# A change to a kernel

A Trainium2 kernel in Tile. Each change is traced through the code before it is run; then its result is given, and at the end why.

## The inputs

From the reference program:

~~~python
D_MODEL = 1024
BATCH = 1
SEQ = 2048
DEPTH = 1
GRID_W = 64
CTX_LEN = 256
MLA_HEADS = 8
MLA_Q_RANK = 256
MLA_KV_RANK = 256
MLA_NOPE = 64
MLA_ROPE = 32
MLA_V = 64
MLA_SCALE = (MLA_NOPE + MLA_ROPE) ** -0.5
Q_BLOCK = 128
RET_HEADS = 4
RET_DK = 128
RET_DV = 128
RET_CHUNK = 128
D_FF = 2816
CONV_WIDTH = 3
ROPE_BASE = 10000.0
EPS = 1e-6
MLA_WIDTH = MLA_HEADS * MLA_V
RET_WIDTH = RET_HEADS * RET_DV
MIX_WIDTH = MLA_WIDTH + RET_WIDTH
IN_SIZES = (MLA_Q_RANK, MLA_KV_RANK, MLA_ROPE, RET_HEADS * RET_DK, RET_HEADS * RET_DK, RET_WIDTH, RET_WIDTH)
IN_SPLITS = tuple(int(v) for v in np.cumsum(IN_SIZES)[:-1])
IN_COLS = int(sum(IN_SIZES))
kernel_name = 'hybrid_mla_retention_dit_block'
_drawn_inputs = setup_inputs
def setup_inputs(seed: int = 0) -> dict:
    key = jax.random.key(seed)
    ks = jax.random.split(key, 21)
    nrm = lambda k, shape, scale: jax.random.normal(k, shape, jnp.float32) * scale
    h = jnp.arange(RET_HEADS, dtype=jnp.float32)
    decay_init = jnp.log(-jnp.log(1.0 - 2.0 ** (-5.0 - h)))
    return {
        'x': nrm(ks[0], (BATCH, SEQ, D_MODEL), 1.0),
        'c': nrm(ks[1], (BATCH, D_MODEL), 1.0),
        'ctx': nrm(ks[2], (BATCH, CTX_LEN, D_MODEL), 1.0),
        'c_ctx': nrm(ks[3], (D_MODEL,), 1.0),
        'w_ada': nrm(ks[4], (DEPTH, D_MODEL, 6 * D_MODEL), 0.5 * D_MODEL ** -0.5),
        'b_ada': nrm(ks[5], (DEPTH, 6 * D_MODEL), 0.02),
        'g_norm1': 1.0 + nrm(ks[6], (DEPTH, D_MODEL), 0.02),
        'w_in': nrm(ks[7], (DEPTH, D_MODEL, IN_COLS), D_MODEL ** -0.5),
        'g_q': 1.0 + nrm(ks[8], (DEPTH, MLA_Q_RANK), 0.02),
        'w_uq': nrm(ks[9], (DEPTH, MLA_Q_RANK, MLA_HEADS * (MLA_NOPE + MLA_ROPE)), MLA_Q_RANK ** -0.5),
        'g_kv': 1.0 + nrm(ks[10], (DEPTH, MLA_KV_RANK), 0.02),
        'w_ukv': nrm(ks[11], (DEPTH, MLA_KV_RANK, MLA_HEADS * (MLA_NOPE + MLA_V)), MLA_KV_RANK ** -0.5),
        'ret_decay': decay_init[None, None, :] + nrm(ks[12], (DEPTH, 2, RET_HEADS), 0.05),
        'g_ret': 1.0 + nrm(ks[13], (DEPTH, RET_WIDTH), 0.02),
        'w_out': nrm(ks[14], (DEPTH, MIX_WIDTH, D_MODEL), MIX_WIDTH ** -0.5),
        'g_norm2': 1.0 + nrm(ks[15], (DEPTH, D_MODEL), 0.02),
        'w_up': nrm(ks[16], (DEPTH, D_MODEL, 2 * D_FF), D_MODEL ** -0.5),
        'conv_w': nrm(ks[17], (DEPTH, CONV_WIDTH, 2 * D_FF), CONV_WIDTH ** -0.5),
        'conv_b': nrm(ks[18], (DEPTH, 2 * D_FF), 0.02),
        'w_down': nrm(ks[19], (DEPTH, D_FF, D_MODEL), D_FF ** -0.5),
        'g_final': 1.0 + nrm(ks[20], (D_MODEL,), 0.02),
    }
def setup_inputs(seed=0):
    import zlib
    import numpy as np
    out = dict(_drawn_inputs(seed))
    spreads = {}
    factors = {'ctx': 3.08,
     'c_ctx': 2.945,
     'g_norm1': 8.0,
     'g_q': 8.0,
     'w_uq': 3.984,
     'g_kv': 8.0,
     'g_ret': 8.0,
     'g_norm2': 8.0,
     'conv_b': 8.0,
     'g_final': 2.947}
    for name, (base, spread) in spreads.items():
        noise = np.random.default_rng([zlib.crc32(name.encode()), seed]).standard_normal(out[name].shape)
        drawn = base * np.exp(spread * noise) if base else spread * noise
        out[name] = __import__('jax').numpy.asarray(drawn.astype(out[name].dtype))
    for name, factor in factors.items():
        out[name] = (out[name] * factor).astype(out[name].dtype)
    return out
~~~

## The kernel

This version passes the check below. Parts that the changes do not touch are left out, as marked.

~~~python
from contextlib import ExitStack
import numpy as np
import concourse.bass as bass
import concourse.tile as tile
from concourse import mybir
from concourse._compat import with_exitstack
F32 = mybir.dt.float32
F32R = mybir.dt.float32r
BF16 = mybir.dt.bfloat16
AF = mybir.ActivationFunctionType
ALU = mybir.AluOpType
AX = mybir.AxisListType
PSUM = bass.MemoryType.PSUM
DRAM = bass.MemoryType.DRAM
P = 128
S = 2048
L = 256
D = 1024
KT = D // P
NT = S // P
NC = L // P
NK = S + L
NKT = NK // P
H = 8
RH = 4
FF = 2816
NF = FF // P
# ... lines 28 to 32 left out
def hybrid_block(ctx: ExitStack, tc: tile.TileContext, x, xT, c, cx, c_ctx, w_ada1, b_ada1, w_ada2, b_ada2, g_norm1,
                 w_mla, w_ret, g_q, w_uq, g_kv, w_ukv, ret_decay, g_ret, w_out, g_norm2, w_up,
# ... lines 35 to 37 left out
    def tpool(**kw):
        if kw.get("space") is not DRAM:
            kw["reuse_waits"] = "tile"
        return tc.tile_pool(**kw)
    const = ctx.enter_context(tpool(name="const", bufs=1))
    small = ctx.enter_context(tpool(name="small", bufs=3))
    dram = ctx.enter_context(tpool(name="dram", bufs=1, space=DRAM))
    def f32(ap):
        return ap.bitcast(F32)
    def dma(o, i):
        nc.sync.dma_start(out=f32(o) if o.dtype == F32R else o, in_=f32(i) if i.dtype == F32R else i)
    def store(o, i):
        act.dma_start(out=f32(o) if o.dtype == F32R else o, in_=f32(i) if i.dtype == F32R else i)
# ... lines 51 to 74 left out
    hT_d = [dt_([P, KT, P], f"hT_d{i}") if i < NT else dt_([P, 2, KT, P], f"hT_d{i}", F32R) for i in range(NT + NC)]
    BLK = [(i * 512, min(512, NK - i * 512)) for i in range(5)]
    qn_d = [[dt_([512, 512], f"qn_d{a}_{b}", F32R) for b in range(4)] for a in range(2)]
    qp_d = [[dt_([256, 512], f"qp_d{a}_{b}", F32R) for b in range(4)] for a in range(2)]
    kn_d = [[dt_([512, n], f"kn_d{a}_{b}", F32R) for b, (_, n) in enumerate(BLK)] for a in range(2)]
    kp_d = [dt_([P, n], f"kp_d{b}", F32R) for b, (_, n) in enumerate(BLK)]
    v_d = [dt_([H, P, n // P, P], f"v_d{b}", F32R) for b, (_, n) in enumerate(BLK)]
    mod_d = dt_([4, D], "mod_d")
    qb_d = [dt_([P, RH, P], f"qb_d{i}") for i in range(NT)]
    kvb_d = [dt_([P, RH, P], f"kvb_d{i}") for i in range(NT)]
    y_d = [dt_([P, 2, RH * P], f"y_d{i}") for i in range(NT)]
    sb0_d = dt_([P, RH, P], "sb0_d")
    ri_d = dt_([H, NT, P], "ri_d")
    oT_d = [dt_([P, S], f"oT_d{t}") for t in range(4)]
    oR_d = dt_([4, P, S], "oR_d")
    xn_d = [dt_([P, D], f"xn_d{i}") for i in range(NT)]
    CHK = [(0, 640, 0), (640, 640, 638), (1280, 768, 1276)]
    CNX = 768
    WSET = (("A1", "A2"), ("S3", "G2"), ("S1", "S4"), ("S2",))
    upw_d = [[dt_([P, len(ks), 2, 512], f"upw_d{f}_{n}", F32R) for n, ks in enumerate(WSET)] for f in range(NF)]
    wo_d = [dt_([P, 2, 2, 512], f"wo_d{t}", F32R) for t in range(KT)]
    dwn_d = [dt_([P, 2, 2, 512], f"dwn_d{f}", F32R) for f in range(NF)]
    h2_d, t_d = [[dt_([P, KT, n + 4], f"{k}_d{c_}") for c_, (_, n, _) in enumerate(CHK)] for k in ("h2", "t")]
    cvp = ctx.enter_context(tpool(name="cvp", bufs=1))
# ... lines 99 to 102 left out
    wmm = wmx.enter_context(tpool(name="wm", bufs=1))
    with ExitStack() as rf:
        wr = {}
        wr[0] = [wmm.tile([P, KT, MW], F32R, name=f"wr0_{a}", tag=f"wm{a}")[:, :, 0:512] for a in range(2)]
        def open_w(j):
            p_ = rf.enter_context(tpool(name=f"wr{j}", bufs=1))
# ... lines 109 to 114 left out
        wp = rf.enter_context(tpool(name="rfw", bufs=1))
# ... lines 116 to 119 left out
        hTp = rf.enter_context(tpool(name="hTp", bufs=3))
        open_w(1)
        xtp = rf.enter_context(tpool(name="xtp", bufs=2))
# ... lines 123 to 141 left out
        def prep(ti):
            xc, rB = ready.pop(ti)
            hs = []
            for b in range(2):
# ... lines 146 to 153 left out
                store(hT_d[ti][:, bs, :], xc[:, bs, :])
                hs.append(hT)
            return hs
        def kv_state(first, kvs):
            for n, kv in enumerate(kvs):
                w = RH // len(kvs)
                for a, d in enumerate((sf, sb0)):
# ... lines 161 to 175 left out
        trp = rf.enter_context(tpool(name="rft", bufs=2, space=PSUM))
        with tpool(name="ada", bufs=1) as ap_, tpool(name="adap", bufs=1, space=PSUM) as pp:
# ... lines 178 to 181 left out
            th = ap_.tile([P, 2, KT], F32, name="th")
            act.activation(th, cv, AF.Tanh, scale=0.5)
            dve.scalar_tensor_tensor(out=sc_, in0=th, scalar=1.0, in1=cv, op0=ALU.add, op1=ALU.mult)
# ... lines 185 to 205 left out
            store(lg.rearrange("p a b -> p (a b)"), bcast(ret_decay))
# ... lines 207 to 214 left out
            po = {(i, j): pp.tile([P, 512], F32, name=f"po{i}{j}") for i in range(NC) for j in (1, 2)}
            pr = {}
            def gemv(b, q):
                if q == 0:
                    pr[b] = pp.tile([P, 512], F32, name="pr", bufs=2)
# ... lines 220 to 227 left out
                for n, (s_, w_) in enumerate(ops):
# ... lines 229 to 231 left out
            def columns(b):
                ts = slice(2 * b, 2 * b + 2)
                rows = ap_.tile([5, 512], F32, name="rows")
                store(rows[4:5, :], b_ada1[b:b + 1, :])
                act.copy(rows[0:4, :], pr.pop(b)[0:4, :])
# ... lines 237 to 274 left out
            for i in range(NC):
                store(hT_d[NT + i], hx[:, :, :, i * P:(i + 1) * P])
# ... lines 277 to 280 left out
                for n in range(2):
                    kv = pp.tile([P, 2, 2, P], F32, name="kv", tag="pr", bufs=2)
                    for h in range(2):
                        kv_mm(kv[:, h], kr, vz, 2 * n + h)
                    kvs.append(kv)
                kv_state(i == 0, kvs)
            store(sb0_d, sb0)
        modp = rf.enter_context(tpool(name="modp", bufs=1))
        open_w(3)
        stp = rf.enter_context(tpool(name="stp", bufs=3))
        wk = rf.enter_context(tpool(name="rf", bufs=1))
        pp = rf.enter_context(tpool(name="rfp", bufs=2, space=PSUM))
# ... lines 293 to 309 left out
        def project(hT, j):
            o = pp.tile([P, 512], F32, name="pj", bufs=3)
# ... lines 312 to 315 left out
        def mod_units(mp):
            for g in range(8):
                cs = slice(g * 512, (g + 1) * 512)
                acg = mp.tile([P, 512], F32, name="acg")
                for t in range(KT):
# ... lines 321 to 327 left out
                    yield
# ... lines 329 to 338 left out
                store(mod_d[g // 2:g // 2 + 1, (g % 2) * 512:(g % 2 + 1) * 512], bg)
# ... lines 340 to 355 left out
        def queries(ti, qr):
# ... lines 357 to 363 left out
            store(qb_d[ti].rearrange("p a b -> p (a b)"), qb)
# ... lines 365 to 381 left out
        def states(kr, vz):
            kvp = pp.tile([P, RH, 2, P], F32, name="kv", bufs=1)
# ... lines 384 to 390 left out
        def scores(qT, kT):
            at = trp.tile([P, 512], F32, name="tr")
            for h in range(RH):
                hs = slice(h * P, (h + 1) * P)
                pe.matmul(at[:, hs], lhsT=kT[:, hs], rhs=qT[:, hs], start=True, stop=True)
            ad = wk.tile([P, RH * P], F32, name="ad")
            dve.tensor_tensor(out=ad, in0=at, in1=dmat.rearrange("p a b -> p (a b)"), op=ALU.mult)
            return ad
        for ti in range(NT):
            hT = nxt
            if ti + 1 < NT:
# ... lines 402 to 404 left out
            if ti + 1 < NT:
# ... lines 406 to 434 left out
            store(kvb_d[ti], kvb)
            if ti + 1 < NT:
                qT, qf = queries(ti, qr)
                ad = scores(qT, kT)
            yp = pp.tile([P, 512], F32, name="yp", bufs=1)
# ... lines 440 to 445 left out
            store(y_d[ti][:, 0, :], yy)
            for h in range(RH if ti + 1 < NT else 0):
# ... lines 448 to 452 left out
            store(y_d[ti][:, 1, :], tg)
    raw = ctx.enter_context(tpool(name="raw", bufs=2, side="right"))
    def slot(tag):
        if tag in ("dst", "th2"):
            return w1.tile([P, D], F32, name=tag)
        return raw.tile([P, D], F32, name=tag, bufs=2 if tag == "ust" else 1)
    WO_ORDER = (4, 5, 6, 7, 0, 1, 2, 3)
    kqx = ExitStack()
    kq = kqx.enter_context(tpool(name="kq", bufs=1, side="right"))
    kp = kq.tile([P, NK], F32R, name="kp")
    ka_first = kq.tile([P, NK], F32R, name="ka_first")
# ... lines 464 to 477 left out
    with tpool(name="mpw", bufs=1) as wmp, tpool(name="mp", bufs=2) as wk, \
            tpool(name="mpp", bufs=2, space=PSUM) as pp:
        groups = [[NT, NT + 1]] + [list(range(a, b)) for a, b in ((0, 4), (4, 8), (8, 12), (12, 14), (14, 16))]
        fetched = {}
        HENG = dve, pool
        def fetch_h(ti):
            hT = wk.tile([P, 2, KT, P], F32R, name="hT")
            tb = None
            if ti >= NT:
# ... lines 487 to 495 left out
        flat = [(g, gi, ti) for g in groups for gi, ti in enumerate(g)]
        fetch_h(flat[0][2])
        wq = [wmp.tile([P, 2, D], F32R, name=f"wq{a}") for a in range(2)]
        wkv = [wmp.tile([P, 2, D], F32R, name=f"wkv{a}") for a in range(2)]
        for w, src in ((wkv, w_ukv), (wq, w_uq)):
# ... lines 501 to 507 left out
        def front(ti):
            hT, tb = fetched.pop(ti)
            pm = pp.tile([P, 2, 512], F32, name="pm")
# ... lines 511 to 515 left out
        def mid(ti, pm, tb, gi, cT, kp4):
# ... lines 517 to 526 left out
            ro = kp4[:, gi]
            if tb is not None:
# ... lines 529 to 535 left out
                pool.tensor_tensor(out=ro, in0=t1.rearrange("p a b -> p (a b)").unsqueeze(1).broadcast_to([P, 4, 32]),
                                   in1=t2.rearrange("p a b c -> p (a b c)").unsqueeze(1).broadcast_to([P, 4, 32]),
                                   op=ALU.add)
            else:
                for b in range(4):
                    dve.tensor_copy(ro[:, b, :].rearrange("p (a b) -> p a b", a=2), kpe)
            return cn
        def back(cn, gi, cT):
            ps = pp.tile([P, 512], F32, name="tr")
# ... lines 545 to 548 left out
        def group_units(g, cT, kp4):
            n = len(g) * P
            t0 = g[0] * P
            lat = g[0] < NT
            tail = g[-1] == NT - 1
            banks, bufs = [], []
            def bank():
                if not tail:
                    return pp.tile([P, 512], F32, name="pj")
                if not banks:
                    pm = pp.tile([P, 2, 512], F32, name="pm")
                    banks.extend([pm[:, 0, :], pm[:, 1, :]])
                return banks.pop(0)
            ps = pp.tile([P, 512], F32, name="tr")
# ... lines 563 to 578 left out
            def put(src, dst, row):
                if tail:
# ... lines 581 to 583 left out
                    hi, lo = bufs.pop(0)
# ... lines 585 to 588 left out
                dma(dst[0][blk][row:row + P, o0:o0 + n], hi[:, 0:n])
                dma(dst[1][blk][row:row + P, o0:o0 + n], lo[:, 0:n])
            for mi in range(4):
                o = proj(wkv, mi * P, 2)
                put(o[:, 0:n], kn_d, mi * P)
                yield
            if lat:
                for mi in range(2):
                    o1 = proj(wq, 512 + mi * P, 0)
# ... lines 598 to 603 left out
                    yield
                    o2 = proj(wq, 768 + mi * P, 0)
# ... lines 606 to 608 left out
                    yield
            for gi, ti in enumerate(g):
# ... lines 611 to 617 left out
                yield
            if not lat:
                return
            for mi in range(4):
                o = proj(wq, mi * P, 0)
                put(o[:, 0:n], qn_d, mi * P)
                yield
        units = iter(())
        cur = {}
        pend = []
        done = None
        for k_, (g, gi, ti) in enumerate(flat):
# ... lines 630 to 636 left out
            if pend:
                pend.pop()()
            take(units, 2)
            cn = mid(ti, pm, tb, gi, cur["cT"], cur["kp4"])
            c_ = cur
            def fin(cn=cn, gi=gi, g=g, c_=c_):
                back(cn, gi, c_["cT"])
            pend.append(fin)
            if gi == len(g) - 1:
                take(units, 99)
                pend.pop()()
                if done is not None and done[0] < 12 or done == groups[0]:
                    load_k(ka_first, 0, done[0] // 4)
                    load_kp(done[0] // 4)
                    if done[0] == 0:
                        load_q(q_first, 0, 0)
                units = group_units(g, c_["cT"], c_["kp4"])
                done = g
        take(units, 4)
        load_k(ka_first, 0, 3)
        load_kp(3)
        take(units, 99)
    wmx.close()
    w0x = ExitStack()
    w0 = w0x.enter_context(tpool(name="at0", bufs=1))
    w1 = w0x.enter_context(tpool(name="at1", bufs=1))
    wo = {}
    OENG = dve
    def load_wo(t, home):
        pl_, tag, bufs = home
        wo[t] = pl_.tile([P, 2, 2, 512], F32R, name=f"wo{t}", tag=tag, bufs=bufs)
        dma(wo[t], wo_d[t])
    def ow_load(ti, oT, xt):
        ts = slice(ti * P, (ti + 1) * P)
        hi, lo = oT
        dma(lo[:, 4:8, :], oR_d[:, :, ts].rearrange("a p t -> p a t"))
        for t in range(4):
            dma(lo[:, t, :], oT_d[t][:, ts])
        dma(xt, x[ts, :])
        for t0, t1 in ((4, 8), (0, 2), (2, 3), (3, 4)) if ti < 2 else ((4, 8), (0, 4)):
            split(hi[:, t0:t1], lo[:, t0:t1], f32(lo[:, t0:t1]), OENG)
    def ow_acc(oT, ps, j, n0, n1):
        for n in range(n0, n1):
# ... lines 680 to 686 stand in the diff
        rbA = w1.tile([P, 4, RH, P], F32, name="rbA")
        rbB = w1.tile([P, 4, RH, P], F32, name="rbB")
        sb = wk.tile([P, RH, P], F32, name="sb", bufs=1)
        dma(sb, sb0_d)
        grB = rbB[:, 3].rearrange("p a b -> p (a b)")
        dma(grB, bcast(g_ret))
        pool.tensor_scalar(out=grB, in0=grB, scalar1=0.5, scalar2=None, op0=ALU.mult)
        def ret_load(ti):
            dma(rbA[:, 0], qb_d[ti])
            dma(rbA[:, 1], kvb_d[ti])
            dma(rbA[:, 2:4].rearrange("p a b c -> p a (b c)"), y_d[ti])
        def ret_back(ti):
            qb = rbA[:, 0]
            kvb = rbA[:, 1]
            yg = rbA[:, 2:4].rearrange("p a b c -> p a (b c)")
            cp = pp.tile([P, 512], F32, name="tr", bufs=4)
            for h in range(RH):
                pe.matmul(cp[:, h * P:(h + 1) * P], lhsT=qb[:, h, :], rhs=sb[:, h, :], start=True, stop=True)
            y = rbB[:, 0]
            yf = y.rearrange("p a b -> p (a b)")
            dve.tensor_tensor(out=yf, in0=cp, in1=yg[:, 0, :], op=ALU.add)
            pool.tensor_tensor(out=sb, in0=sb, in1=gch[:, 1, :].unsqueeze(2).broadcast_to([P, RH, P]), op=ALU.mult)
            pool.tensor_tensor(out=sb, in0=sb, in1=kvb, op=ALU.add)
            pool.tensor_tensor(out=yg[:, 1, :], in0=yg[:, 1, :], in1=grB, op=ALU.mult)
            yield
            st = small.tile([P, RH, 6], F32, name="bst")
            mv = small.tile([P, RH, 2], F32, name="bmv")
            for h in range(RH):
                dve.bn_stats(out=st[:, h, :], in_=y[:, h, :])
                dve.bn_aggr(out=mv[:, h, :], in_=st[:, h, :])
            r = rms_inv(mv[:, :, 1], RH)
            nm = small.tile([P, RH], F32, name="nm")
# ... lines 719 to 722 left out
            yield
            ps = pp.tile([P, 512], F32, name="tr", bufs=4)
            for h in range(RH):
                pe.transpose(ps[:, h * P:(h + 1) * P], y[:, h, :], ident)
            if ti:
                ret_load(ti - 1)
            oT = rbB[:, 1]
            act.copy(oT, ps.rearrange("p (a b) -> p a b", a=RH))
            store(oR_d[:, :, ti * P:(ti + 1) * P].rearrange("a p t -> p a t"), oT)
            yield
        def ret_all():
            ret_load(NT - 1)
            for ti in reversed(range(NT)):
                yield from ret_back(ti)
        CH = BLK
        QW = 512
        QN = QW // P
        state = {}
        def load_kv(h):
            if h == 0:
                ka = ka_first
            else:
                ka = (w0, w1)[h % 2].tile([P, NK], F32R, name=f"ka{h % 2}", bufs=1)
                for b in range(5):
                    load_k(ka, h, b)
            vv = (w0, wk)[h % 2].tile([P, NKT, P], F32R, name=f"vv{h % 2}", bufs=1)
            for b, (o, n) in enumerate(BLK):
                dma(vv[:, o // P:(o + n) // P, :], v_d[b][h])
            return ka, vv
        NI = H * NT
        def fetch(i):
            h, qi = divmod(i, NT)
            if qi == 0:
                state["kv", h] = load_kv(h)
            if qi % QN == 0:
# ... lines 758 to 770 stand in the diff
            c0, cn = CH[ci]
            qs = slice((qi % QN) * P, (qi % QN + 1) * P)
            sc = pps.tile([P, 512], F32, name="sc")
            for a in range(3):
                pe.matmul(sc[:, 0:cn], lhsT=q[:, a, qs], rhs=(ka if a < 2 else kp)[:, c0:c0 + cn],
                          start=(a == 0), stop=(a == 2))
            dve.tensor_scalar(out=p[:, c0:c0 + cn], in0=sc[:, 0:cn], scalar1=SCALE, scalar2=None, op0=ALU.mult,
                              op1=ALU.max, accum_out=mx[:, ci:ci + 1])
        def soft(i):
            h, qi = divmod(i, NT)
            mx = state.pop(("mx", i))
            nb = small.tile([P, 1], F32, name="nb")
            dve.tensor_reduce(out=nb, in_=mx[:, 0:5], op=ALU.max, axis=AX.X, negate=True)
            p = state["p", i]
            b, k = divmod(qi, QN)
            if k == 0:
                state["rs", h, b] = small.tile([P, QN], F32, name="rs")
            act.activation(p, p, AF.Exp, bias=nb, accum_out=state["rs", h, b][:, k:k + 1])
        def inv(h, b):
            rs = state.pop(("rs", h, b))
            dve.reciprocal(rs, rs)
            ps = pp.tile([P, 512], F32, name="tr", bufs=4)
            pe.transpose(ps[0:QN, 0:P], rs, ident)
            rt = wk.tile([QN, P], F32, name="rt")
            dve.tensor_copy(rt, ps[0:QN, 0:P])
            store(ri_d[h, b * QN:(b + 1) * QN, :], rt)
        def inv_load(h, b):
            rB = wk.tile([64, QW], F32, name="rB")
            store(rB, bcast(ri_d[h, b * QN:(b + 1) * QN, :].rearrange("a b -> (a b)"), 64))
            state["rB", h, b] = rB
        def tr(i, ci):
            j = i // 2
            k0, kn = 4 * ci, min(4, NKT - 4 * ci)
            if i % 2 == 0:
                state["pT", j, ci] = (wk.tile([P, 4, 256], F32R, name="ph", bufs=6),
                                      wk.tile([P, 4, 256], F32R, name="pl", bufs=6))
            ph, pl = state["pT", j, ci]
            p = state["p", i]
            ps = pp.tile([P, 512], F32, name="tr", bufs=4)
# ... lines 810 to 813 left out
            if ci == 4:
                state.pop(("p", i))
        def pv(j, ci):
            h, pj = divmod(j, NT // 2)
            ph, pl = state.pop(("pT", j, ci))
            vv = state["kv", h][1]
            if ci == 0:
                state["o", j] = pp.tile([P, 512], F32, name="pv")
            o = state["o", j]
# ... lines 823 to 828 left out
            state.pop(("o", j))
            b, r = divmod(pj, 2)
            if r == 0:
                state["oT"] = wk.tile([64, QW], F32, name="oT")
            oT = state["oT"]
            tmp = wk.tile([64, 256], F32, name="otmp")
            act.copy(tmp, o[64:128, 0:256])
            dve.tensor_tensor(out=oT[:, r * 256:(r + 1) * 256], in0=o[0:64, 0:256], in1=tmp, op=ALU.add)
            if pj == NT // 2 - 1:
                state.pop(("kv", h))
            if r == 0:
                return
            state["fin", h, b] = oT
            if j == NI // 2 - 1:
                out_block(h, b)
        def out_block(h, b):
            oT = state.pop(("fin", h, b))
            pool.tensor_tensor(out=oT, in0=oT, in1=state.pop(("rB", h, b)), op=ALU.mult)
            row = (h % 2) * 64
            store(oT_d[h // 2][row:row + 64, b * QW:(b + 1) * QW], oT)
        def late_weights():
            gt2 = slot("th2")
            dma(gt2, bcast(mod_d[3]))
            late = []
            def put(dst, src, k, cast=pool.tensor_copy):
                n_wp[0] += 1
                third = n_wp[0] % 3 == 0 and state["i"] > NT + 1
                w = (kq.tile([P, 2, 2, 512], F32R, name="wp3", tag="ka_first") if third else
                     w1.tile([P, 2, 2, 512], F32R, name="wp", bufs=2))[:, 0:k]
                src = src.rearrange("p (k f) -> p k f", k=k)
                cast(w[:, :, 0, :], src)
                pool.tensor_tensor(out=w[:, :, 1, :], in0=src, in1=f32(w[:, :, 0, :]), op=ALU.subtract)
# ... lines 861 to 872 stand in the diff
                dma(ra, w_up[f])
                dma(rg, w_up[f + NF])
                h = [slice(0, 512), slice(512, 1024)]
                yield
                put(upw_d[f][0], ra, 2)
                pool.tensor_tensor(out=s[:, h[0]], in0=rg[:, h[0]], in1=rg[:, h[1]], op=ALU.add)
                yield
                pool.tensor_tensor(out=rg[:, h[0]], in0=ra[:, h[0]], in1=rg[:, h[0]], op=ALU.subtract)
                put(upw_d[f][1], rg, 2)
                yield
                pool.tensor_tensor(out=ra[:, h[0]], in0=s[:, h[0]], in1=ra[:, h[0]], op=ALU.subtract)
                pool.tensor_tensor(out=s[:, h[1]], in0=ra[:, h[1]], in1=ra[:, h[0]], op=ALU.subtract)
                put(upw_d[f][2], s, 2, act.copy)
                yield
                put(upw_d[f][3], ra[:, h[0]], 1)
                wd = slot("dst")
                dma(wd, w_down[f * P:(f + 1) * P, :])
                yield
                pool.tensor_tensor(out=wd, in0=wd, in1=gt2, op=ALU.mult)
                put(dwn_d[f], wd, 2, act.copy)
                yield
            for dst, w in late:
                dma(dst, w)
            yield
        WO_FILL = [[(j, n) for n in range(n0, n1) for j in range(2)] for n0, n1 in ((0, 1), (1, 4), (4, 8))]
        def first_wo(i, k):
            j, n = WO_FILL[i][k]
            ow_acc(oT0, wps[j], j, n, n + 1)
# ... lines 901 to 907 stand in the diff
        for i in range(NI + 3):
            if i + 1 < NI:
                fetch(i + 1)
            todo = []
            if i < NI:
                todo += [(c, qk, i, c) for c in range(5)]
            if 0 <= i - 2 < NI:
                todo += [(c + 0.5, tr, i - 2, c) for c in range(5)]
            j = (i - 3) // 2
            if i >= 3 and j < NI // 2:
                if i % 2:
                    todo += [(3.7, pv, j, 0), (4.7, pv, j, 1)]
                else:
                    todo += [(0.7, pv, j, 2), (1.7, pv, j, 3), (2.7, pv, j, 4)]
            if i % QN == 2 and i > 2:
                todo += [(1.2, inv_load, *divmod((i - 3) // QN, NT // QN))]
            if i % QN == 3 and i > 6:
                todo += [(0.4, out_block, *divmod((i - 7) // QN, NT // QN))]
            if i == NI:
                wps = [pps.tile([P, 512], F32, name="sc") for _ in range(2)]
            if i >= NI:
                todo += [(6 * (i == NI) + 0.2 + 0.5 * n, first_wo, i - NI, n) for n in range(len(WO_FILL[i - NI]))]
            for _, f_, a_, b_ in sorted(todo, key=lambda v: v[0]):
                f_(a_, b_)
            if i < NI:
                soft(i)
            if i % QN == 1 and 1 < i <= NI + 1:
                inv(*divmod((i - 2) // QN, NT // QN))
# ... lines 936 to 942 stand in the diff
            for m in range(KT):
                if n == (2, 3, 4, 5, 8, 9, 13, 13)[m]:
                    load_wo(WO_ORDER[m], WO_HOME[m])
            if n == 8:
                mB = [w1.tile([P, D], F32, name="mB0", tag="gtB")]
                dma(mB[0], bcast(mod_d[1]))
                g2B = slot("dst")
                dma(g2B, bcast(g_norm2))
                oT0 = kq.tile([P, 2, KT, P], F32R, name="oT0", tag="ka_first")
                xt0 = kq.tile([P, D], F32, name="xt0", tag="q_first")
                ow_load(0, (oT0[:, 0], oT0[:, 1]), xt0)
                oT0 = oT0[:, 0], oT0[:, 1]
            if i == NI - 1:
                oT1 = kq.tile([P, 2, KT, P], F32R, name="oT1", tag="kp")
                oT1 = oT1[:, 0], oT1[:, 1]
        for j in range(2):
            js = slice(j * 512, (j + 1) * 512)
            dve.tensor_tensor(out=xt0[:, js], in0=wps[j], in1=xt0[:, js], op=ALU.add)
    HK = KT // 2
    upp = ctx.enter_context(tpool(name="upp", bufs=1, space=PSUM))
    uw = {}
    USEQ = [(f, k) for _ in CHK for f in range(NF) for k in ("A1", "S1", "S2", "S3", "G2", "A2", "S4")]
    UHOME = []
    n_uw = [0]
    def up_load(n=1):
        for _ in range(n):
            m = n_uw[0]
            if m == len(USEQ):
                return
            n_uw[0] += 1
            f, k = USEQ[m]
            pl_, tag, bufs = UHOME[m % len(UHOME)]
            w = pl_.tile([P, 2, HK, P], F32R, name=tag, tag=tag, bufs=bufs)
            n = next(n for n, ks in enumerate(WSET) if k in ks)
            dma(w.rearrange("p a k f -> p a (k f)"), upw_d[f][n][:, WSET[n].index(k)])
            uw[f, k] = w
    TK = ("X", "T1", "T2", "T3", "T4", "V", "W")
    def up_sums(c_, k, va, vb):
        nh = CHK[c_][1] // 2 + 2
        dma(va, h2_d[c_][:, k, :])
        dma(vb, h2_d[c_][:, HK + k, :])
# ... lines 984 to 991 stand in the diff
                   "T4": (t_d, 1, 0), "T2": (t_d, 1, 1)}[k]
        T[k] = [pl_.tile([P, HK, nh], F32R, name=f"{k}{a}", tag=tags[a] if tags else f"{k}{a}") for a in range(2)]
        dma(T[k][1], d[c_][:, r * HK:(r + 1) * HK, h * nh:(h + 1) * nh])
    def tok_split(T, k):
        split(T[k][0], T[k][1], f32(T[k][1]), TENG[TK.index(k)])
    def up_tokens():
        pl_ = tp0
        nh = CHK[0][1] // 2 + 2
        T = {}
        def tile(k, a, dt=F32R, name=None):
            return pl_.tile([P, HK, nh], dt, name=name or f"{k}{a}", tag=f"{k}{a}")
        def sp(k, src, eng):
            split(T[k][0], T[k][1], src, eng)
        x, y, w = tile("T4", 0, F32, "rx"), tile("T4", 1, F32, "ry"), tile("T2", 0, F32, "rw")
        v = [slot("ust").rearrange("p (t n) -> p t n", t=2)[:, :, 0:nh] for _ in range(2)]
        def put(b, ps, a0, a1, o):
            for h in range(2):
                c0, c1 = max(a0, h * nh), min(a1, (h + 1) * nh)
                if c0 < c1:
                    src = ps[:, :, c0 - o:c1 - o]
                    ds = slice(c0 - h * nh, c1 - h * nh)
                    if b == 0:
                        dve.tensor_copy((x, y)[h][:, :, ds], src)
                    elif h:
                        act.copy(w[:, :, ds], src)
                    else:
                        for n in range(2):
                            act.copy(v[n][:, :, ds], src[:, 2 * n:2 * n + 2])
        def op(o, a, b):
            dve.tensor_tensor(out=o, in0=a, in1=b, op=ALU.subtract)
        def steps():
            for k in ("X", "T1", "T3", "V", "W"):
                T[k] = [tile(k, a) for a in range(2)]
            sp("X", x, pool)
            yield
            sp("W", w, dve)
            yield
# ... lines 1029 to 1031 left out
            yield
# ... lines 1033 to 1035 left out
            yield
            sp("T3", y, pool)
            yield
# ... lines 1039 to 1041 left out
            yield
            T["T2"] = [tile("T2", a) for a in range(2)]
            sp("T2", x, pool)
            yield
# ... lines 1046 to 1049 left out
            yield
        return T, steps(), put
    def prod(ps, w, t, nh):
        for k in range(HK):
            for a, b in ((0, 0), (0, 1), (1, 0)):
                pe.matmul(ps[:, 0:nh], lhsT=w[:, a, k, :], rhs=t[b][:, k, :],
                          start=(k == 0 and a == b), stop=(k == HK - 1 and a == 1))
    n_up = [-1]
    def up_bank():
        n_up[0] += 1
        n = n_up[0] % 6
        return UPS[n // 3].tile([P, 512], F32, name=f"u{n}", bufs=1)
    SUM0 = 4
    TENG = (dve, pool, dve, pool, dve, pool, dve)
    COVER = 0
    NX = 4
    with tpool(name="owp", bufs=1) as wp, tpool(name="ow", bufs=2) as wk, \
            tpool(name="owps", bufs=2, space=PSUM) as pp:
        def ow_in(ti, oT=None):
            if oT is None:
                oT = [wk.tile([P, KT, P], F32R, name=f"oT{a}") for a in range(2)]
            xt = wk.tile([P, D], F32, name="xt")
            ow_load(ti, oT, xt)
            return oT, xt
        in1 = ow_in(1, oT1)
        in2 = ow_in(2)
        mB.append(wp.tile([P, D], F32, name="mB1"))
        dma(mB[1], bcast(mod_d[2]))
        dve.scalar_tensor_tensor(out=mB[1], in0=mB[1], scalar=1.0, in1=g2B, op0=ALU.add, op1=ALU.mult)
        def ow_mm(ti, oT, xt):
            for j in range(2):
                js = slice(j * 512, (j + 1) * 512)
                ps = pp.tile([P, 512], F32, name="op", bufs=3)
                ow_acc(oT, ps, j, 0, KT)
                dve.tensor_tensor(out=xt[:, js], in0=ps, in1=xt[:, js], op=ALU.add)
            return xt
        def ow_fin(ti, xt):
            store(xn_d[ti], xt)
            junk = wk.tile([P, D], BF16, name="junk", bufs=1)
# ... lines 1089 to 1095 stand in the diff
        def ow_tr(ti, o, pp=pp, wk=wk, tags=("tr", "hT")):
            for b in range(2):
                ps = pp.tile([P, 512], F32, name=tags[0])
                for j in range(4):
                    t = 4 * b + j
                    pe.transpose(ps[:, j * P:(j + 1) * P], o[:, t * P:(t + 1) * P], ident)
                ps = ps.rearrange("p (a b) -> p a b", a=4)
                hT = None
                for c_, (_, n, l0) in enumerate(CHK):
                    a0, a1 = max(ti * P, l0), min(ti * P + P, l0 + n + 4)
                    if a0 >= a1:
                        continue
                    if c_ == 0:
                        put0(b, ps, a0, a1, ti * P)
                        continue
                    if hT is None:
                        hT = wk.tile([P, 512], F32, name=tags[1]).rearrange("p (a b) -> p a b", a=4)
                        if b:
                            act.copy(hT, ps)
# ... lines 1115 to 1121 stand in the diff
        UHOME += [(uwp, f"w{n}", 1) for n in range(5)] + [(raw, "ust", 2)] * 2
        cw = uwp.tile([P, 2 * NF, 4], F32, name="cw")
        dma(cw, conv_w)
        dve.tensor_scalar(out=cw[:, 0:NF, :], in0=cw[:, 0:NF, :], scalar1=0.5, scalar2=None, op0=ALU.mult)
        t0x = ExitStack()
        tp0 = t0x.enter_context(tpool(name="tp0", bufs=1, side="right"))
        TT, tk, put0 = up_tokens()
# ... lines 1129 to 1141 stand in the diff
        UPS = upp, pp
        sx = ctx_sx.enter_context(tpool(name="sx", bufs=1))
        def sx_tile(a, dt=F32):
            return sx.tile([P, HK, CNX // 2 + 2], dt, name=f"sx{a}", tag=f"sx{a}")
        UHOME += [(w1, f"wx{n}", 1) for n in range(NX)]
        up_load(NX)
        junk = w1.tile([P, 512], BF16, name="junk")
        def conv(f, u, W, y0, cn):
            y = w1.tile([P, CNX + 8], F32, name="ya" if f < NF else "yg")
            pool.memset(y[:, 1:2], 0.0)
            pool.memset(y[:, W + 2:W + 3], 0.0)
            act.activation(y[:, 2:2 + W], u, AF.Identity, bias=cw[:, f, 3:4], scale=cw[:, f, 1:2])
            dve.scalar_tensor_tensor(out=y[:, 3:3 + W], in0=u, scalar=cw[:, f, 0:1], in1=y[:, 3:3 + W],
                                     op0=ALU.mult, op1=ALU.add)
            dve.scalar_tensor_tensor(out=y[:, 1:1 + W], in0=u, scalar=cw[:, f, 2:3], in1=y[:, 1:1 + W],
                                     op0=ALU.mult, op1=ALU.add)
            return y[:, 2 + y0:2 + y0 + cn]
        def pair(f, T, W, y0, cn, nxt, fill, tail, zs, hook):
            nh = W // 2
            ug = w1.tile([P, CNX + 4], F32, name="ug")[:, 0:W]
            ua = wk.tile([P, CNX + 4], F32, name="ua")[:, 0:W]
            g1, g2, a1, a2 = ug[:, 0:nh], ug[:, nh:W], ua[:, 0:nh], ua[:, nh:W]
            def step(k, t):
                ps = up_bank()[:, 0:nh]
                prod(ps, uw.pop((f, k)), T[t], nh)
                return ps
            def prep(k):
                up_load()
            def add(o, p_, i):
                dve.tensor_tensor(out=o, in0=p_, in1=i, op=ALU.add)
            act.copy(g1, step("A1", "X"))
            prep("A1")
# ... lines 1174 to 1199 left out
            yg = conv(NF + f, ug, W, y0, cn)
            th = slot("th")[:, 0:cn]
            act.activation(th, yg, AF.Tanh, scale=0.5)
# ... lines 1203 to 1206 left out
            def tail():
                dve.scalar_tensor_tensor(out=th, in0=th, scalar=1.0, in1=yg, op0=ALU.add, op1=ALU.mult)
                ya = conv(f, ua, W, y0, cn)
                dve.tensor_tensor(out=th, in0=th, in1=ya, op=ALU.mult)
                z = [wk.tile([P, CNX], F32R, name=f"z{a}", bufs=4)[:, 0:cn] for a in range(2)]
                split(z[0], z[1], th)
                zs[f] = z
            return tail
        def down(ch, acc, fs, zs, j):
# ... lines 1216 to 1218 left out
            for f in fs:
                w = wk.tile([P, 2, 512], F32R, name="dw", bufs=4)
                dma(w, dwn_d[f][:, j])
                ws.append((w[:, 0, :], w[:, 1, :]))
# ... lines 1223 to 1225 left out
            last = fs[-1] == NF - 1 and j == 1
            if fs[-1] == NF - 1:
                if ch < 2:
                    gfB[j] = wk.tile([P, 512], F32, name="dst", bufs=2)
# ... lines 1230 to 1232 left out
            yield
            for ti in range(cn // P):
                ts = slice(ti * P, (ti + 1) * P)
                d = pp.tile([P, 512], F32, name="d")
                for n_, (z, w) in enumerate((zs[f], w) for f, w in zip(fs, ws)):
                    mm3(d, (z[0][:, ts], z[1][:, ts]), w, n_ == 0, n_ == len(fs) - 1)
                dve.tensor_tensor(out=acc[:, ti, js], in0=acc[:, ti, js], in1=d, op=ALU.add)
                if fs[-1] == NF - 1:
# ... lines 1241 to 1246 left out
                yield
        def final(tt, a, ms):
# ... lines 1249 to 1254 left out
            if tt < NT - 1:
# ... lines 1256 to 1259 left out
        units = []
        cur = [iter(())]
        gfB = {}
        ms = w1.tile([P, 2 * CNX // P], F32, name="msf")
        def queue(*a):
            for j in range(2):
                units.append(down(*a, j))
                if len(units) == 1:
                    next(units[0])
        def nxt_unit():
            for _ in cur[0]:
                pass
            cur[0] = units.pop(0) if units else iter(())
            if units:
                next(units[0])
        def fill(k):
            if k < FILL:
                next(cur[0], None)
        tail = int
        for ch, (t0, cn, l0) in enumerate(CHK):
            W = cn + 4
            acc = None
            zs = {}
            TN = {}
            def hook(i):
                if ch == 0 and f == NF - 1:
                    tok_load(TN, 1, TK[i], tp0)
                    if i > 1:
                        tok_split(TN, TK[i - 2])
            for f in range(NF):
                if ch == 1 and f == 10:
                    tok_load(TN, 2, "X", sx, ("sx0", "sx1"))
                    tok_split(TN, "X")
# ... lines 1293 to 1299 stand in the diff
                    queue(ch, acc, [f - 2, f - 1], zs)
                if f > 2 or ch:
                    nxt_unit()
                tail = pair(f, TT, W, t0 - l0, cn, nxt, fill, tail, zs, hook)
                if ch == 0 and SUM0 <= f < SUM0 + 8:
                    c_, k = 1 + (f - SUM0) // 4, (f - SUM0) % 4
                    up_sums(c_, k, *[sx_tile(m).rearrange("p a b -> p (a b)")[:, 0:CHK[c_][1] + 4] for m in range(2)])
            queue(ch, acc, [NF - 2, NF - 1], zs)
            tail()
            tail = int
            if ch == 0:
                for k in TK[5:]:
                    tok_split(TN, k)
            if ch == 1:
                t0x.close()
                tp1 = ctx.enter_context(tpool(name="tp1", bufs=1, side="right"))
                for k in TK[1:]:
                    tok_load(TN, 2, k, tp1)
                for k in TK[1:]:
                    tok_split(TN, k)
                    next(cur[0], None)
            if ch < 2:
                TT = TN
                for _ in range(COVER):
                    nxt_unit()
                    for _ in cur[0]:
                        pass
            else:
                while units:
                    nxt_unit()
                for _ in cur[0]:
                    pass
# ... lines 1332 to 1351 left out
    return rope_q, rope_k, rope_r, np.ascontiguousarray(rconst.astype(f)), np.eye(P, dtype=f)
def _arrange(inp):
# ... lines 1354 to 1366 left out
    arr = [
        ("x", a["x"][0]), ("xT", a["x"][0].reshape(NT, P, KT, P).transpose(0, 3, 2, 1)), ("c", a["c"][0]), ("cx", a["ctx"][0]), ("c_ctx", a["c_ctx"]),
# ... lines 1369 to 1373 left out
        ("w_out", a["w_out"][0]), ("g_norm2", a["g_norm2"][0]), ("w_up", a["w_up"][0].reshape(KT, P, 2 * NF, P).transpose(2, 1, 0, 3).reshape(2 * NF, P, D)),
        ("conv_w", np.concatenate([a["conv_w"][0], a["conv_b"]], 0).reshape(4, 2 * NF, P).transpose(2, 1, 0)), ("w_down", a["w_down"][0]),
# ... lines 1376 to 1379 left out
def kernel(**inputs):
# ... lines 1381 to 1384 left out
    for name, a in _arrange(inputs):
        arrays[f"in_{name}_dram"] = a
        args.append(nc.dram_tensor(f"in_{name}_dram", a.shape, mybir.dt.from_np(a.dtype), kind="ExternalInput").ap())
    args.append(nc.dram_tensor("out_0_dram", (S, D), F32, kind="ExternalOutput").ap())
# ... lines 1389 to 1392 left out
~~~

## The check

Each version is built for the chip and then run in the instruction-level simulator with its race detector on. The run must end, and the outputs must be finite and agree with the reference within bounds. A version can fail by a data race, a semaphore race, a deadlock, NaN or inf, wrong values, a read of memory that it has not written, or a refusal by the build. The simulator fills memory that was never written with NaN and refuses most reads of bytes that still belong to an earlier tile. Tile gives a tile its slot at its first write; tiles of one tag take their slots in the order in which the code first writes them, while other ready work may be reordered; a deadlock over slots is found when the kernel is built. The race detector takes semaphore waits and drains, with what follows from them, as order. Queue order serves between TensorE's matmuls and transposes, except in the row-tile case below; on another engine it does not order a compute instruction's write after an earlier compute instruction's read, whatever the distance. It also counts as data races, when nothing orders them, two engines on one PSUM bank and 32-partition quadrant, reads included; two matmuls from different row tiles of one tiling mode into one bank and quadrant; and two Pool instructions in which different Q7 cores both read or both write the same 16 partitions, the cores being counted from each operand's start partition. A wait on an engine's compute instruction covers its earlier compute instructions. Most reads of SBUF or PSUM bytes last written under another tensor's name are refused, padding included.

## Change 1, to the kernel above

~~~diff
--- before.py
+++ after.py
@@ -680,7 +680,7 @@
             t = WO_ORDER[n]
             mm3(ps, (oT[0][:, t, :], oT[1][:, t, :]),
                 (wo[t][:, j, 0, :], wo[t][:, j, 1, :]), n == 0, n == KT - 1)
-    with tpool(name="at", bufs=2) as wk, \
+    with tpool(name="at", bufs=2) as wk, tpool(name="atq", bufs=2) as wq, \
             tpool(name="atp", bufs=1, space=PSUM) as pp, tpool(name="ats", bufs=3, space=PSUM) as pps:
         gtB = w1.tile([P, D], F32, name="gtB")
         dma(gtB, bcast(mod_d[0]))
@@ -758,13 +758,13 @@
                 if i == 0:
                     state["q", 0] = q_first
                 else:
-                    state["q", i // QN] = wk.tile([P, 3, QW], F32R, name="qp")
+                    state["q", i // QN] = wq.tile([P, 3, QW], F32R, name="qp")
                     load_q(state["q", i // QN], h, qi // QN)
         def qk(i, ci):
             h, qi = divmod(i, NT)
             if ci == 0:
                 state["mx", i] = small.tile([P, 8], F32, name="mx")
-                state["p", i] = (wk, wk, w1)[i % 3].tile([P, NK], F32, name=f"p{i % 3}", bufs=1)
+                state["p", i] = (wq, wq, w1)[i % 3].tile([P, NK], F32, name=f"p{i % 3}", bufs=1)
             ka = state["kv", h][0]
             q = state["q", i // QN]
             mx, p = state["mx", i], state["p", i]
@@ -861,12 +861,20 @@
                 late.append((dst, w))
                 if len(late) > 1:
                     dma(*late.pop(0))
-            for t in WO_ORDER:
-                ro = slot("ust")
-                dma(ro, w_out[t * P:(t + 1) * P, :])
-                yield
+            raws = []
+            def raw_wo(n):
+                if n < KT:
+                    raws.append(slot("ust"))
+                    dma(raws[n], w_out[WO_ORDER[n] * P:(WO_ORDER[n] + 1) * P, :])
+            raw_wo(0)
+            raw_wo(1)
+            yield
+            for n, t in enumerate(WO_ORDER):
+                ro = raws[n]
                 dve.tensor_tensor(out=ro, in0=ro, in1=gtB, op=ALU.mult)
                 put(wo_d[t], ro, 2, act.copy)
+                yield
+                raw_wo(n + 2)
                 yield
             for f in range(NF):
                 ra, rg, s = slot("ust"), slot("ust"), slot("th")
@@ -901,7 +909,7 @@
         rets = ret_all()
         n_wp = [0]
         prep = late_weights()
-        prepped, n_prep = 0, 2 * KT + 6 * NF + 1
+        prepped, n_prep = 0, 2 * KT + 6 * NF + 2
         WO_HOME = (w0, "ka0", 1), (w0, "vv0", 1), (w1, "rbA", 1), (w1, "rbB", 1), (w1, "wp", 2), (w1, "wp", 2), \
             (w1, "ka1", 1), (w1, f"p{(NI - 3) % 3}", 1)
         fetch(0)
@@ -936,7 +944,7 @@
             if i >= 4 and i % 2 == 0:
                 next(rets, None)
             state["i"] = i
-            while prepped < n_prep * (i - 1) // (NI - 18) and prepped < n_prep:
+            while prepped < n_prep * (i - 3) // (NI - 20) and prepped < n_prep:
                 next(prep, None)
                 prepped += 1
             n = i - (NI - 14)
@@ -984,8 +992,8 @@
         x, y, v, w = va[:, 0:nh], va[:, nh:], vb[:, 0:nh], vb[:, nh:]
         for o, i0, i1 in ((x, y, x), (y, w, y), (w, w, x), (v, v, w)):
             pool.tensor_tensor(out=o, in0=i0, in1=i1, op=ALU.subtract)
-        store(t_d[c_][:, k, :], va)
-        store(t_d[c_][:, HK + k, :], vb)
+        dma(t_d[c_][:, k, :], va)
+        dma(t_d[c_][:, HK + k, :], vb)
     def tok_load(T, c_, k, pl_, tags=None):
         nh = CHK[c_][1] // 2 + 2
         d, r, h = {"X": (h2_d, 0, 0), "V": (h2_d, 1, 0), "W": (h2_d, 1, 1), "T1": (t_d, 0, 0), "T3": (t_d, 0, 1),
@@ -1089,7 +1097,7 @@
             ms = small.tile([P, 1], F32, name="ms")
             act.activation(junk, xt, AF.Square, scale=D ** -0.5, accum_out=ms)
             r = rms_inv(ms, 1)
-            o = slot(("th2", "th")[ti % 2])
+            o = slot(("th", "dst", "th2")[ti % 3])
             dve.scalar_tensor_tensor(out=o, in0=xt, scalar=r[:, 0:1], in1=mB[1], op0=ALU.mult, op1=ALU.mult)
             pool.tensor_tensor(out=o, in0=o, in1=mB[0], op=ALU.add)
             return o
@@ -1115,7 +1123,7 @@
                         else:
                             dve.tensor_copy(hT, ps)
                     store(h2_d[c_][:, 4 * b:4 * b + 4, a0 - l0:a1 - l0], hT[:, :, a0 - ti * P:a1 - ti * P])
-        pend = ow_fin(0, xt0)
+        pend = [ow_fin(0, xt0)]
         x_ = ow_mm(1, *in1)
         kqx.close()
         uwp = ctx.enter_context(tpool(name="uwp", bufs=1, side="right"))
@@ -1129,13 +1137,15 @@
         for ti in range(1, NT):
             if ti > 1:
                 x_ = ow_mm(ti, *(in2 if ti == 2 else ow_in(ti)))
-            ow_tr(ti - 1, pend)
-            pend = ow_fin(ti, x_)
-            if 6 <= ti < 10:
+            if ti > 1:
+                ow_tr(ti - 2, pend.pop(0))
+            pend.append(ow_fin(ti, x_))
+            if 7 <= ti < 11:
                 next(tk)
                 next(tk)
             if ti == 12:
                 up_load(7)
+        ow_tr(NT - 2, pend.pop(0))
     w0x.close()
     with tpool(name="ffc", bufs=1) as w1, tpool(name="ff", bufs=2) as wk, ExitStack() as ctx_sx, \
             tpool(name="ffp", bufs=2, space=PSUM) as pp:
@@ -1293,7 +1303,7 @@
                 nxt = f + 1 if f < NF - 1 else 0 if ch < 2 else None
                 FILL = 6 if f < 4 else cn // P + 1
                 if ch == 0 and f == 1:
-                    ow_tr(NT - 1, pend, pp, wk, ("d", "dst"))
+                    ow_tr(NT - 1, pend.pop(0), pp, wk, ("d", "dst"))
                 if f % 2 == 0 and f > 1:
                     if f == 2:
                         acc = w1.tile([P, CNX // P, D], F32, name="acc")
~~~

### Trace

1. Hunks in order.
   - (a) New SBUF pool `atq`, bound to `wq`, opened beside `at`.
   - (b) `qp` (default two buffers), `p0` and `p1` (`bufs=1`) move from `wk` to `wq`; `p2` stays in `w1`.
   - (c) `late_weights` preloads `w_out` rows into the two `ust` slots, two tiles ahead, and adds a yield.
   - (d) `n_prep` gains one.
   - (e) The pacing becomes `n_prep * (i - 3) // (NI - 20)`.
   - (f) `up_sums` writes `t_d` with `dma` (sync queue) in place of `store` (`act` queue).
   - (g) `ow_fin` rotates `o` over `th`, `dst`, `th2`.
   - (h) `pend` becomes a list, `ow_tr` runs two tiles behind, the token steps run at `ti` 7 to 10, and a closing `ow_tr(NT - 2, ...)` is added.
   - (i) The late `ow_tr(NT - 1, ...)` pops the list.

2. Hunk (a). Does rebinding `wq` break the projection closures that named the weight list `wq`? `proj(wq, ...)` sits in `group_units`, whose generators look the name up late. The last one is run out by `take(units, 4)` and `take(units, 99)`, before `wmx.close()` and before the new `with`. A group yields at most 4 + 4 + 4 + 4 = 16 times, so 99 exhausts it. The lookup in `fetch` and `qk` happens after the binding. Closed.

3. Hunk (b). `qp` was in a pool with `bufs=2` and is again. `p0` and `p1` name `bufs=1` explicitly. The tiles only move between two pools open over the same span, so the sum of bytes is the same. Does any other line name `wk` for these tags? The home `(w1, f"p{(NI - 3) % 3}", 1)` gives 125 % 3 = 2, thus `p2`, still in `w1`. Closed.

4. Hunk (c), by hand. The first `next` does `raw_wo(0)`, `raw_wo(1)`: `slot("ust")` gives two buffers, each first written by its DMA. The second `next` runs n = 0: the VectorE multiply by `gtB`, then `put` (ScalarE cast, Pool subtract), then a yield. The third does `raw_wo(2)`, which takes the slot of `raws[0]`, whose last reader is that Pool subtract, earlier in the code. At n = 5 `raw_wo(7)` takes the slot of `raws[5]`; at n = 6 and 7 `n < KT` is false. Then `ra` and `rg` take the slots of `raws[6]` and `raws[7]`, both already consumed by `put`. No more than two `ust` tiles are live at once.

5. Could the slots form a cycle? The load of row n + 2 waits for `put` n, whose subtract needs a `wp` slot. For puts on `wp`, put n reuses the slot of put n - 2, and that tile's outgoing DMA was issued in put n - 1 by `if len(late) > 1: dma(*late.pop(0))`. For n = 2, `put` 1 had already issued the DMA of tile 0. The sync queue therefore holds that DMA ahead of the load that depends on it. No cycle.

6. Are the row and the destination still matched? `WO_ORDER[n]` selects the load, and `for n, t in enumerate(WO_ORDER)` uses `raws[n]` with `wo_d[t]`. They agree for every n, for example n = 0 with t = 4 and n = 7 with t = 3.

7. Hunk (d). Yields: 1 at the start, 2 for each of 8 tiles = 16, 6 for each of 22 `f` = 132, and 1 after the flush: 150. `n_prep` is 16 + 132 + 2 = 150. The 150th `next` runs the code that flushes `late` and stops at the last yield. The old total was 149 by the same count, so the constant follows.

8. Hunk (e). `NI` is 128, so the divisor is 108. At i = 0 to 2 the quotient is negative and the loop does not run; at i = 4 it is 150 // 108 = 1; at i = 60 it is 79; at i = 111 it is 150. The old formula also ended at i = 111. The first consumers of `wo_d` are `load_wo` calls at n = 2, that is i = 116. `gtB` is replaced by `mB0` at n = 8, i = 122, and `ka_first` by `oT0` at the same trip. All come later. `wp3` on the `ka_first` tag is still gated by `state["i"] > NT + 1`, 18 or more, while the head 0 scores end at i = 15. Closed.

9. Hunk (f). `va` and `vb` are F32, and the `dma` helper casts only F32R operands, so shapes and bytes stay. Is `t_d` still ordered before `tok_load` reads it? Two DMAs on one queue are not ordered by it, as the Trainium skill's DMA page warns; a completion wait is needed. Tile records accesses and places that wait, both for `t_d` and for the next `sx_tile` load into the same buffer. The Pool subtracts depend only on loads placed earlier, so the sync queue cannot block its own predecessor. `h2_d` of both chunks is complete, since `ow_tr(NT - 1, ...)` runs at f = 1 and `SUM0` is 4.

10. Hunk (g). Tags: ti = 0 `th`, 1 `dst`, 2 `th2`, 3 `th`. `dst` in `w1` has one buffer and holds `g2B`. Is `g2B` overwritten before its use? Its last printed read is the `mB[1]` update, in the code before `ow_fin(0, xt0)`; `dst` is first taken by `ow_fin(1, x_)`. `th2` last held `gt2`, used only in `late_weights`, finished at i = 111. `th` held `s`, likewise finished. No stale read.

11. Hunk (h), the list. After `ow_fin(0)` it holds [0]. At ti = 1 nothing is popped: [0, 1]. At ti = 2 `ow_tr(0)` pops, then 2 is appended: [1, 2]. At ti = 3 `ow_tr(1)`, then 3 takes `th`, whose tile 0 was read by `ow_tr(0)` at ti = 2. At ti = 15 `ow_tr(13)`, leaving [14, 15]; the added line takes 14 and leaves [15]. The reuse distance of 3 exceeds the lag.

12. Do the pools live long enough? Tile 14 is in `th2` of `w1` (14 % 3 = 2) and is read inside the `owp` block, before `w0x.close()`. Tile 15 survives the close: 15 % 3 = 0 gives `th`, in `raw`, which is opened on `ctx`. Had it landed in `w1` it would be read after that pool's close; it does not. In `ff`, `pair(0, ...)` first-writes the next `th` ahead of the call at f = 1. Does that block? The transposes of tile 15 do not need the new `th`, so as ready work they may go first, and the new `th` takes the slot afterwards. Tile 15 sat on that same tag before the change (15 % 2 = 1).

13. The token steps. Chunk 0 covers columns 0 to 643, so tile 5 supplies its last four. `ow_tr(5)` now runs at ti = 7, before the first `next(tk)` in that trip. The generator has 8 yields, and trips 7 to 10 take two each: all 8, ending before `up_load(7)` at ti = 12 wants the `ust` slots. `put0` exists before the first `ow_tr(0)` at ti = 2.

14. PSUM and engines: `tr` and `op` keep their buffer counts, and no new operand type or Pool access to PSUM appears. Hunk (i) pops the single remaining element.

15. Weighing: no fault remains. The riskiest new access is the write of `ow_fin(1)` into `dst`, closed by the earlier `mB[1]` line that ends the use of `g2B`; next is tile 15 across `w0x.close()`, closed by 15 % 3 selecting `th` in `raw`. The forecast is a pass, the remaining doubt lying in left-out lines and slot scheduling.

Verdict before the run: it passes the check (chance of passing: 88 in 100).

### Result

The version passed the check. It also gave the right result on a Trainium2 chip.

## Why change 1 passed

A near version read memory that it had not written, or went out of bounds:

~~~text
RuntimeError: Attempt to read data for sbuf tensor rw_21180 (id: 2505) accessed memory that's potentially conflicting with
  - cn_7250 (line 522, id: 913)
  - oT_20552 (line 832, id: 2445)
  - pl_20747 (line 806, id: 2468)
  - oT_20906 (line 832, id: 2484)
~~~

From that version to this one:

~~~diff
--- before.py
+++ after.py
@@ -993,6 +993,6 @@
         for o, i0, i1 in ((x, y, x), (y, w, y), (w, w, x), (v, v, w)):
             pool.tensor_tensor(out=o, in0=i0, in1=i1, op=ALU.subtract)
-        store(t_d[c_][:, k, :], va)
-        store(t_d[c_][:, HK + k, :], vb)
+        dma(t_d[c_][:, k, :], va)
+        dma(t_d[c_][:, HK + k, :], vb)
     def tok_load(T, c_, k, pl_, tags=None):
         nh = CHK[c_][1] // 2 + 2
@@ -1141,5 +1141,5 @@
                 ow_tr(ti - 2, pend.pop(0))
             pend.append(ow_fin(ti, x_))
-            if 6 <= ti < 10:
+            if 7 <= ti < 11:
                 next(tk)
                 next(tk)
~~~

The easiest place to break was the token generator's timing. Tiles are now transposed two trips late: trip `ti` runs `ow_tr(ti - 2, ...)`. Chunk 0 is `(0, 640, 0)`, so its tiles cover columns 0 to 643 with `nh` = 322, and `w` (named `rw`) holds columns 322 to 643. Columns 640 to 643, the last four of `w`, come only from tile 5, so from `ow_tr(5)` at `ti` = 7.

The second `next(tk)` runs `sp("W", w, dve)`, which reads all of `w`. With `if 7 <= ti < 11`, it follows `ow_tr(5)` in the same trip. The near version kept `6 <= ti < 10`: trip 6 had transposed only up to tile 4, so the split read four columns per row that `rw` had not yet written. The message names `rw` and lists older tiles (`cn`, `oT`, `pl`) on its memory. The first step, on `x`, is safe in trip 6, since columns 0 to 321 end in tile 2; hence `rw` fails first.

The deciding rule is the check's refusal of bytes still belonging to an earlier tile; the message applies it. Before the change, trip 6 ran `ow_tr(ti - 1, pend)`, tile 5. The other differing lines, `store` to `dma` in `up_sums`, do not touch `rw`.

The trace in hindsight. The forecast was right. Step 13 decided it: tile 5 supplies the last four columns, and `ow_tr(5)` at `ti` = 7 comes before the first `next(tk)` of that trip. Step 15 nevertheless ranked `dst` and tile 15 as riskiest. Recounted and correct: 150 yields against `n_prep` 150, `late_weights` finished at i = 111 before the load of `wo_d` at 116, and a tag distance of 3 over a lag of 2. Step 13's count of 8 yields assumes none in the left-out lines of `steps()`. Step 12 rested on transposes being free to go ahead of the `th` of `pair(0, ...)`. The result settles both doubts for the build and this run.

To carry over. When a software-pipelined producer is delayed by one trip, recompute for each consumer the trip in which its last columns are written, partial edge columns included, and move the consumer's trip range with it.
